# A change to a kernel

A Trainium2 kernel in Tile. Each change is traced through the code before it is run; then its result is given, and at the end why.

## The inputs

From the reference program:

~~~python
D_MODEL = 1024
BATCH = 1
SEQ = 512
DEPTH = 1
D_MIX = D_MODEL
CONV_W = D_MIX // 4
LRU_W = (D_MIX - CONV_W) // 2
GLA_V = D_MIX - CONV_W - LRU_W
CONV_K = 31
LRU_CONV_K = 4
LRU_BLOCKS = 6
LRU_BW = LRU_W // LRU_BLOCKS
LRU_C = 8.0
GLA_HEADS = 4
GLA_DV = GLA_V // GLA_HEADS
GLA_DK = GLA_DV // 2
GLA_RANK = 16
GLA_TAU = 16.0
GLA_CHUNK = 64
IN_WIDTH = 2 * CONV_W + 2 * LRU_W + 2 * GLA_HEADS * GLA_DK + GLA_V + GLA_RANK + GLA_V
N_GROUPS = 4
EXPERTS_PER_GROUP = 4
TOP_K = 2
D_EXPERT = D_MODEL // 2
EPS = 1e-6
DEPTH_2 = 2
GRID_W = 64
NA_HEADS = 8
NA_HEAD_DIM = 64
NA_WIN_ROWS = 8
NA_WIN_COLS = 16
NA_QCOL_BLOCK = NA_WIN_COLS
NA_KCOL_BLOCK = 2 * NA_WIN_COLS
SW_HEADS = 8
SW_KV_HEADS = 2
SW_HEAD_DIM = 64
SW_WINDOW = 128
SW_BLOCK = 128
REL_BUCKETS = 32
REL_MAX_DIST = 128
D_FF = 2816
N_BRANCHES = 2
NEG = -1e30
NA_WIDTH = NA_HEADS * NA_HEAD_DIM
SW_Q_WIDTH = SW_HEADS * SW_HEAD_DIM
SW_KV_WIDTH = SW_KV_HEADS * SW_HEAD_DIM
_drawn_inputs = setup_inputs
def setup_inputs(seed=0):
    out = dict(first_inputs(seed))
    for name, value in second_inputs(seed + 1).items():
        if name != "x":
            out[name + "_2"] = value
    return out
def setup_inputs(seed=0):
    import zlib
    import numpy as np
    out = dict(_drawn_inputs(seed))
    spreads = {}
    factors = {'g_mix': 6.214,
     'conv_dw_b': 7.455,
     'conv_ln_g': 8.0,
     'conv_ln_b': 8.0,
     'lru_conv_b': 6.082,
     'lru_b_a': 8.0,
     'lru_b_i': 8.0,
     'gla_b_gate': 8.0,
     'gla_norm_g': 8.0,
     'g_ffn': 5.124,
     'b_route_group': 8.0,
     'b_route_expert': 8.0,
     'mix_norm_2': 4.49,
     'b_gate_2': 8.0,
     'na_q_norm_2': 8.0,
     'na_k_norm_2': 8.0,
     'na_rpb_2': 5.418,
     'sw_q_norm_2': 8.0,
     'sw_k_norm_2': 8.0,
     'sw_sink_2': 8.0,
     't5_rel_table_2': 8.0}
    for name, (base, spread) in spreads.items():
        noise = np.random.default_rng([zlib.crc32(name.encode()), seed]).standard_normal(out[name].shape)
        drawn = base * np.exp(spread * noise) if base else spread * noise
        out[name] = __import__('jax').numpy.asarray(drawn.astype(out[name].dtype))
    for name, factor in factors.items():
        out[name] = (out[name] * factor).astype(out[name].dtype)
    return out
~~~

## The kernel

This version passes the check below. Parts that the changes do not touch are left out, as marked.

~~~python
import itertools
import math
from contextlib import ExitStack
import numpy as np
import concourse.bacc as bacc
import concourse.bass as bass
import concourse.tile as tile
from concourse import mybir
from concourse.bass_utils import run_bass_kernel_spmd
F32 = mybir.dt.float32
F32R = mybir.dt.float32r
I32 = mybir.dt.int32
AF = mybir.ActivationFunctionType
OP = mybir.AluOpType
AX = mybir.AxisListType
PSUM = bass.MemoryType.PSUM
DRAM = bass.MemoryType.DRAM
EPS = 1e-6
NEG = -1e30
P = 128
S = 512
D = 1024
KT = D // P
MT, MR, MB = 23, 4, 4
ORDER = "c0 q1 v l0 q0 r1 c1 r2 r2 r1 g r0 w l2 l1 r0 k w o"
NL = 3
FF = 22
FH = 11
def _ap(a, off, dims):
    return bass.AP(tensor=a.tensor, offset=a.offset + off, ap=[list(d) for d in dims])
class K:
    def __init__(self, ctx, tc, A):
        self.tc, self.nc, self.A = tc, tc.nc, A
        pool = lambda name, bufs, **kw: ctx.enter_context(tc.tile_pool(name=name, bufs=bufs, **kw))
# ... lines 35 to 42 left out
        self.ident = self.const([P, P], "ident")
        nc.gpsimd.memset(self.ident, 0.0)
        nc.gpsimd.affine_select(self.ident, self.ident, pattern=[[1, P]], compare_op=OP.not_equal,
                                fill=1.0, base=0, channel_multiplier=-1)
# ... lines 47 to 54 left out
    def nm(self, s):
        self.n += 1
        return f"{s}{self.n}"
    def const(self, shape, name, dt=F32):
        return self.cpool.tile(shape, dt, name=name, tag=name)
    def phase(self, ctx, name, tiles, raws=0):
        self.tpool = ctx.enter_context(self.tc.tile_pool(name=name, bufs=1, reuse_waits="tile"))
        self.tbufs, self.raws, self.nraw = tiles, raws, 0
        return self.tpool
    def t(self, dt=F32, name="t"):
        return self.tpool.tile([P, 512], dt, name=self.nm(name), tag="t", bufs=self.tbufs)
    def after(self, *ins):
        ctx = ExitStack()
        for i in ins:
            ctx.enter_context(self.tc.issue_after(i.ins))
        return ctx
    def xt(self, dt=F32):
        return self.xpool.tile([P, 512], dt, name=self.nm("x"), tag="x", bufs=13)
    def small(self, shape, name, dt=F32, bufs=4):
        return self.spool.tile(shape, dt, name=self.nm(name), tag=name, bufs=bufs)
    PS = {"mm": 2, "s": 2, "pt": 2, "o": 2}
    live = {}
    def free(self, tag, n=1):
        self.live[tag] -= n
    def ps(self, tag, held=False):
        if held:
            self.live[tag] = self.live.get(tag, 0) + 1
        return self.pspool.tile([P, 512], F32, name=self.nm(tag), tag=tag, bufs=self.PS[tag])
    def weights(self, src, width=2048):
        return self.convert(self.raw(src, width), width)
    def convert(self, raw, width=2048):
        nc = self.nc
        hi = self.wpool.tile([P, 2048], F32R, name=self.nm("hi"), tag="hi", bufs=3)
        lo = self.wpool.tile([P, 2048], F32R, name=self.nm("lo"), tag="lo", bufs=3)
        nc.scalar.copy(hi[:, :width], raw[:, :width])
        nc.vector.tensor_tensor(lo[:, :width], raw[:, :width], hi[:, :width].bitcast(F32), op=OP.subtract)
        return hi, lo
    def raw(self, src, width=2048):
        n = self.nraw % (3 + self.raws)
        self.nraw += 1
        pool, bufs = (self.wpool, 3) if n < 3 else (self.tpool, self.raws)
        raw = pool.tile([P, 2048], F32, name=self.nm("raw"), tag="raw", bufs=bufs)
        self.nc.sync.dma_start(raw[:, :width], src)
        return raw
    def mm3(self, out, lhs, rhs, first, last):
        mm = self.nc.tensor.matmul
        mm(out, lhsT=lhs[0], rhs=rhs[0], start=first, stop=False)
        mm(out, lhsT=lhs[0], rhs=rhs[1], start=False, stop=False)
        mm(out, lhsT=lhs[1], rhs=rhs[0], start=False, stop=last)
# ... lines 104 to 128 left out
class Interleave:
    def __init__(self, k):
        self.k, self.now, self.chains, self.fills = k, 0.0, [], []
    def chain(self, gen):
        self.chains.append([self.now, None, gen])
    def fill(self, gen):
        self.fills.append(gen)
    def _step(self, c):
        try:
            v = next(c[2])
        except StopIteration:
            self.chains.remove(c)
            return
        if isinstance(v[0], str):
            c[1] = v
        else:
            self.now += v[0]
            c[0], c[1] = self.now + v[1], None
# ... lines 147 to 166 left out
    def _idle(self, ok):
        later = [c[0] for c in self.chains if ok(c)]
        assert later, "chains wait for one another's banks"
        self.now = max(self.now + 0.1, min(later))
def block2(k, x, l, out=None, first=None):
    nc, A = k.nc, k.A
    def norm_operands(g, first=None):
        hi, lo, squares = [], [], []
        ssum = None
# ... lines 176 to 190 left out
    def spread(y):
        ps = k.ps("pt")
        for t in range(4):
            nc.tensor.matmul(ps[:, P * t:P * t + P], lhsT=y[:, t:t + 1].to_broadcast([P, P]), rhs=k.ident,
                             start=True, stop=True)
        r = k.t(name="r")
        nc.scalar.copy(r, ps)
        return r
    def first_scale(squares):
        ps = k.ps("pt")
# ... lines 201 to 215 left out
    def row_scale(ssum):
        ps = k.ps("pt")
        for t in range(4):
            nc.tensor.matmul(ps[:, t:t + 1], lhsT=ssum[:, P * t:P * t + P], rhs=k.ones_d, start=True, stop=True)
        y = k.inv_sqrt(ps[:, :4], 4, "rs")
        yield y
        yield spread(y)
    def ffn(pre, final, first=None):
        hi, lo, ssum = norm_operands(k.final_g2 if first else k.g2[pre][:, l], first)
        gu, dn = A[pre + "_gu"], A[pre + "_dn"]
# ... lines 226 to 228 left out
        def evacuate(pg, pu, hid):
            g, u = k.t(name="g"), k.t(name="u")
            nc.vector.tensor_tensor(g, pg, r, op=OP.mult)
            nc.scalar.activation(g, g, AF.Silu)
            nc.vector.tensor_tensor(u, pu, r, op=OP.mult)
            nc.gpsimd.tensor_tensor(u, u, g, op=OP.mult)
            h, o = k.t(F32R, "hh"), k.t(F32R, "hl")
            nc.scalar.copy(h, u)
            nc.vector.tensor_tensor(o, u, h.bitcast(F32), op=OP.subtract)
            hid.append((h, o))
# ... lines 239 to 275 left out
    per = lambda ap: ap.rearrange("p (g r c) -> p g r c", r=8, g=8)
    def head_norm(ps, tag, r, gain, natural, done):
        z = k.t(name="z")
        if natural:
# ... lines 280 to 287 left out
        ms = k.ps("pt", True)
# ... lines 289 to 294 left out
        ms = k.ps("pt", True)
# ... lines 296 to 301 left out
    def softmax_tail(p, lo, hi, nmx, sm, col):
        nc.scalar.activation(p[:, lo:hi], p[:, lo:hi], AF.Exp, bias=nmx[:, col:col + 1],
                             accum_out=sm[:, col:col + 1])
    def na_bias(h):
        raw = k.tpool.tile([P, 272], F32, name=k.nm("braw"), tag="braw", bufs=2)
        nc.gpsimd.dma_start(raw, k.na_src[l * 8 + h].rearrange("j r c n -> (j r c) n"))
        b = k.tpool.tile([P, 3, 4, 8, 8], F32, name=k.nm("bna"), tag="bna", bufs=2)
        for ty, off, order in ((0, 16, ((0, 4, 0),)), (1, 8, ((0, 1, 3), (1, 4, 0))), (2, 0, ((0, 4, 0),))):
            src = raw[:, off:off + 256].rearrange("p (r s c) -> p s r c", r=8, s=4)
            for s0, s1, g0 in order:
                m = k.na_mask[:, ty, s0:s1]
                nc.gpsimd.tensor_tensor(b[:, ty, s0:s1], src[:, g0:g0 + s1 - s0],
                                        m[:, :, None, :].to_broadcast([P, s1 - s0, 8, 8]), op=OP.add)
        return b.rearrange("p t s r c -> p t (s r c)")
    def transposed(grp, evac):
        pt = k.ps("pt", True)
        for a, src in enumerate(grp):
            nc.tensor.transpose(pt[:, P * a:P * a + P], src, k.ident)
        w = P * len(grp)
        pT = k.t(name="pT")
        (nc.scalar.copy if evac else nc.vector.tensor_copy)(pT[:, :w], pt[:, :w])
        k.free("pt")
        return pT
    def na_head(h, q, kk, vt, b, po, done):
        half = slice(64 * (h % 2), 64 * (h % 2) + 64)
        mx, sm = k.small([P, 4], "mx"), k.small([P, 4], "sm")
# ... lines 328 to 379 left out
    def split(ps, view=None):
        h, o = k.t(F32R, "oh"), k.t(F32R, "ol")
        if view is None:
            nc.scalar.copy(h, ps)
            nc.vector.tensor_tensor(o, ps, h.bitcast(F32), op=OP.subtract)
        else:
            src = nat(ps)
            nc.scalar.copy(per(h), src)
            nc.vector.tensor_tensor(per(o), src, per(h.bitcast(F32)), op=OP.subtract)
        return h, o
    def sw_head(hq, q, kk, vt, po, done):
        g = hq // 4
        half = slice(64 * g, 64 * g + 64)
        b = k.tpool.tile([P, 384], F32, name=k.nm("bsw"), tag="bsw", bufs=2)
# ... lines 394 to 432 left out
    def mix():
        hi, lo, ssum = norm_operands(k.g2["mix"][:, l])
        W = A["win2"]
# ... lines 436 to 439 left out
        def proj(blk, j):
            assert k.live.get("mm", 0) < k.PS["mm"]
            ps = k.ps("mm", True)
            for i in range(KT):
                c = slice((j * KT + i) * P, (j * KT + i + 1) * P)
                k.mm3(ps, (blk[0][:, c], blk[1][:, c]), (hi[i], lo[i]), i == 0, i == KT - 1)
                if i == 3:
                    yield 2.6
            st["ps"] = ps
            yield 2.6
        def heads(i, q, kk, vals, res, head, args, view):
            yield "o", 1
            po = k.ps("o", True)
            left = [2]
            def done():
                left[0] -= 1
                if not left[0]:
                    res[i] = split(po, view)
                    k.free("o")
            for a in args:
                yield from head(*a, po, done)
        def na_ready(i):
            if ("q", i) in st and ("k", i) in st:
                bias = [na_bias(h) for h in (2 * i, 2 * i + 1)]
                il.chain(heads(i, None, None, None, ona, na_head,
                               [(h, st["q", i], st["k", i], vt, b) for h, b in zip((2 * i, 2 * i + 1), bias)], None))
        def sw_ready(i):
            if ("sq", i) in st and "sk" in st and "sv" in st:
                il.chain(heads(i, None, None, None, osw, sw_head,
                               [(hq, st["sq", i], st["sk"], st["sv"]) for hq in (i, 4 + i)], "natural"))
        def put(key, ready):
            def done(z):
                st[key] = z
                ready()
            return done
        def sw_all():
            for i in range(4):
                if ("sq", i) in st and not st.get(("swd", i)) and "sk" in st and "sv" in st:
                    st["swd", i] = True
                    sw_ready(i)
        def values(vn):
            yield 0, 0.8
            yield "pt", 1
            pt = k.ps("pt", True)
            for n in range(4):
                nc.tensor.transpose(pt[:, P * n:P * n + P], vn[:, P * n:P * n + P], k.ident)
            vs = k.t(name="v")
            nc.scalar.copy(vs, pt)
            k.free("pt")
            st["sv"] = vs
            yield 0.5, 0.6
            sw_all()
# ... lines 492 to 562 left out
        def branch(blk, j, src):
            ps = k.ps("mm", True)
            for i in range(4):
                c = slice((4 * j + i) * P, (4 * j + i + 1) * P)
                k.mm3(ps, (blk[0][:, c], blk[1][:, c]), src[i], i == 0, i == 3)
            return ps
# ... lines 569 to 596 left out
def block2_consts(k, first):
# ... lines 598 to 628 left out
    ps = k.ps("pt")
# ... lines 630 to 632 left out
    line = k.dpool.tile([8, 512], F32, name="sw_vec", tag="sw_vec")
    nc.sync.dma_start(line, vec[:8])
    k.sw_src = k.dpool.tile([8, P, 384], F32, name="sw_src", tag="sw_src")
    nc.sync.dma_start(k.sw_src, _ap(line, 127, [[512, 8], [-1, P], [1, 384]]))
def na_windows(k):
    k.na_src = k.dpool.tile([16, 2, 8, 8, 272], F32, name="na_src", tag="na_src")
    for j in range(2):
        for c in range(8):
            k.nc.gpsimd.dma_start(k.na_src[:, j, :, c, :],
                                  _ap(k.A["na_rpb"], 255 - 8 * j - c, [[544, 16], [-32, 8], [1, 272]]))
class Block1:
    def __init__(self, k, ctx):
        self.k, self.nc, self.A = k, k.nc, k.A
        nc = self.nc
        self.vec = k.const([P, VEC_W], "vec")
        nc.scalar.dma_start(self.vec, self.A["vec"])
        self.v = {n: self.vec[:, a:a + w] for n, (a, w) in VEC.items()}
    def row(self, off, n):
        t = self.k.t(name="row")
        self.nc.gpsimd.dma_start(t[:, :n], _ap(self.A["rows"], off, [[0, P], [1, n]]))
        return t
    def mix(self):
        k, nc, A, v = self.k, self.nc, self.A, self.v
        with ExitStack() as ctx:
            self._mix(k.phase(ctx, "mix", 41))
            with self.k.tc.manual_schedule(engines={mybir.EngineType.PE}):
                self.out_project()
                self.route()
    def _mix(self, pool):
# ... lines 662 to 684 left out
        xT = []
# ... lines 686 to 693 left out
            pt = k.ps("pt")
# ... lines 695 to 700 left out
        for i in range(KT):
            if i < 3:
                raw = k.raw(A["ada0"][i])
            else:
                raw = k.wpool.tile([P, 2048], F32R, name=k.nm("ada"), tag=("hi", "lo")[i % 2], bufs=3).bitcast(F32)
# ... lines 706 to 720 left out
        hi, lo = [], []
# ... lines 722 to 732 left out
        def split2(z):
            h, o = k.t(F32R, "mh"), k.t(F32R, "ml")
            nc.scalar.mul(h, z, 0.5)
            nc.vector.scalar_tensor_tensor(o, z, 0.5, h.bitcast(F32), op0=OP.mult, op1=OP.subtract)
            return h, o
# ... lines 738 to 744 left out
        def taps(x, w, n, bias):
            u = k.t(name="u")
            nc.vector.tensor_scalar(u, x, w[:, n - 1:n], bias, op0=OP.mult, op1=OP.add)
            for d in range(n - 1, 0, -1):
                nc.vector.scalar_tensor_tensor(u[:, d:], x[:, :S - d], w[:, n - 1 - d:n - d], u[:, d:],
                                               op0=OP.mult, op1=OP.add)
            return u
        def conv_start(i, pv, pg):
            sg = k.t(name="sg")
            nc.scalar.activation(sg, pg, AF.Tanh, scale=0.5)
            nc.vector.scalar_tensor_tensor(sg, sg, 1.0, pv, op0=OP.add, op1=OP.mult)
            k.free("mm", 2)
            u = taps(sg, whalf[:, 31 * i:31 * i + 31], 31, v["conv_b"][:, i:i + 1])
            us.append(u)
            if len(us) == 2:
                il.chain(conv_norm())
# ... lines 761 to 763 left out
            pmn = k.ps("pt", True)
# ... lines 765 to 775 left out
            ps = k.ps("pt", True)
# ... lines 777 to 784 left out
            ps = k.ps("pt", True)
# ... lines 786 to 816 left out
        def lru_x(i, ps):
            x3 = k.t(name="x3")
            nc.scalar.copy(x3, ps)
            k.free("mm")
            xc = taps(x3, v["lru_cw"][:, 4 * i:4 * i + 4], 4, v["lru_cb"][:, i:i + 1])
            il.chain(lru(i, xc))
        def lru_y(i, ps):
            y, w, th = k.t(name="y"), k.t(name="w"), k.t(name="th")
            nc.scalar.activation(w, ps, AF.Square)
            nc.scalar.copy(y, ps)
            k.free("mm")
            nc.vector.tensor_scalar(w, w, 0.044715, 1.0, op0=OP.mult, op1=OP.add)
            nc.gpsimd.tensor_tensor(w, w, y, op=OP.mult)
            nc.scalar.activation(th, w, AF.Tanh, scale=math.sqrt(2.0 / math.pi))
            nc.vector.scalar_tensor_tensor(y, th, 1.0, y, op0=OP.add, op1=OP.mult)
            gy[i] = y
# ... lines 833 to 859 left out
        states = [pool.tile([P, 7, 192], F32, name=f"st{p}", tag=f"st{p}") for p in range(2)]
# ... lines 861 to 863 left out
        gmask = pool.tile([P, 512], F32, name="gmask", tag="gmask")
# ... lines 865 to 873 left out
        def gla_in(key, ps):
            t = k.t(name="qk")
            nc.scalar.copy(t, ps)
            k.free("mm")
            qk[key] = t
            if len(qk) == 4:
                il.chain(gla())
        def out_gate(t, ps):
            th, z = k.t(name="th"), k.t(name="z")
            nc.scalar.activation(th[:, :384], ps[:, :384], AF.Tanh, scale=0.5)
            nc.vector.scalar_tensor_tensor(z[:, :384], th[:, :384], 1.0, ps[:, :384], op0=OP.add, op1=OP.mult)
            k.free("mm")
            nc.gpsimd.tensor_tensor(z[:, :384], z[:, :384], norm_g[:, :384], op=OP.mult)
            sog[t] = z
        def gla():
# ... lines 889 to 892 left out
                ps = k.ps("pt", True)
# ... lines 894 to 945 left out
                pt = k.ps("pt", True)
# ... lines 947 to 984 left out
            for t in range(4):
# ... lines 986 to 997 left out
                o, sq = k.t(name="go"), k.t(name="sq")
                nc.scalar.copy(o[:, :384], po[:, :384])
                k.free("o")
                nc.gpsimd.tensor_tensor(sq[:, :384], o[:, :384], o[:, :384], op=OP.mult)
# ... lines 1002 to 1013 left out
            for i in range(3):
                yield "pt", 1
                pt = k.ps("pt", True)
                for t in range(4):
                    nc.tensor.transpose(pt[:, P * t:P * t + P], oo[t][:, P * i:P * i + P], k.ident)
                mixed[5 + i] = split2(pt)
                k.free("pt")
                yield 0.5, 0
        def mm_free():
            return k.live.get("mm", 0) < k.PS["mm"]
        def fm(blk, j):
            assert mm_free()
            ps = k.ps("mm", True)
            for i in range(KT):
                c = slice((j * KT + i) * P, (j * KT + i + 1) * P)
                k.mm3(ps, (blk[0][:, c], blk[1][:, c]), (hi[i], lo[i]), i == 0, i == KT - 1)
            return ps
        def tm(blks, t):
            assert mm_free()
            ps = k.ps("mm", True)
            for i in range(KT):
                wh, wl = blks[i // 4]
                c = slice((i % 4) * 384, (i % 4 + 1) * 384)
                tk = slice(P * t, P * t + P)
                k.mm3(ps[:, :384], (hi[i][:, tk], lo[i][:, tk]), (wh[:, c], wl[:, c]), i == 0, i == KT - 1)
            return ps
        W, WT = A["win_fm"], A["win_tm"]
        def conv(i):
            with k.after(*((last_a, last_v) if i else ())):
                blk = k.weights(W[i])
            pv = fm(blk, 0)
            yield 5.2
            pg = fm(blk, 1)
            conv_start(i, pv, pg)
            yield 5.2
        def qk_in(i):
            with k.after(last_a, last_v):
                blk = k.weights(W[2 + i])
            for j, n in enumerate("qk"):
                gla_in((n, i), fm(blk, j))
                yield 5.2
        def v_in():
            blks = [k.weights(WT[i], 1536) for i in range(2)]
            for t in range(4):
                ps = tm(blks, t)
                o = k.t(name="vt")
                nc.scalar.copy(o[:, :384], ps[:, :384])
                k.free("mm")
                vt.append(o)
                yield 3.9
        def lru_in(b):
            blk = k.weights(W[4 + b])
            for j in range(2):
                n = 2 * b + j
                (lru_y if n > 2 else lru_x)(n % 3, fm(blk, j))
                yield 5.2
        def gates():
            blks = [k.weights(WT[i], 1536) for i in range(2, 4)]
            for t in range(4):
                out_gate(t, tm(blks, t))
                yield 3.9
        with k.after(last_p):
            na_windows(k)
        def consts():
            block2_consts(k, self)
            yield 0
        self.rows, self.cact = {}, cact
        parts = {"c0": conv(0), "c1": conv(1), "q0": qk_in(0), "q1": qk_in(1), "v": v_in(), "l0": lru_in(0),
                 "l1": lru_in(1), "l2": lru_in(2), "g": gates(), "k": consts(), "w": self.router(), "o": self.out_first(mixed)}
        for i, n in enumerate(("gt1", "sh2", "g2")):
            parts[f"r{i}"] = self.ada_row(n)
        step = lambda g: (yield next(g))
        for n in ORDER.split():
            il.fill(parts[n] if ORDER.split().count(n) == 1 else step(parts[n]))
        il.run()
        self.mixed = mixed
    def ada_sum(self, ps, raw, kt, stop=True):
        self.nc.tensor.matmul(ps, lhsT=self.cact[:, kt:kt + 1].to_broadcast([P, P]), rhs=raw, start=kt == 0,
                              stop=stop and kt == KT - 1)
    def ada_row(self, name):
        k, nc, A = self.k, self.nc, self.A
        s = ("gt1", "sh2", "g2").index(name)
        self.rows[name] = []
        for h in range(2):
# ... lines 1098 to 1111 left out
    def gt2_row(self):
        k, nc, A = self.k, self.nc, self.A
        self.gt2 = [k.ps("s") for _ in range(2)]
        def load(n):
            raws = [k.t(name="ada") for _ in range(4)]
            for i, raw in enumerate(raws):
                nc.sync.dma_start(raw, A["ada1"][6 + n // 2, n % 2][:, 512 * i:512 * i + 512])
            return raws
# ... lines 1120 to 1124 left out
        for n in range(4):
            for i, raw in enumerate(raws.pop(0)):
                self.ada_sum(self.gt2[n // 2], raw, 4 * (n % 2) + i, False)
                if i == 3 and n < 2:
                    raws.append(load(n + 2))
                yield
            if n % 2:
                nc.tensor.matmul(self.gt2[n // 2], lhsT=k.ones[0:1, :], rhs=bias[n // 2][0:1], start=False, stop=True)
                yield
    def router(self):
        k, nc = self.k, self.nc
        line = k.dpool.tile([2, D], F32, name="row2", tag="row2")
        for j, n in enumerate(("g2", "sh2")):
            for h in range(2):
                nc.gpsimd.dma_start(line[j:j + 1, 512 * h:512 * h + 512], self.rows[n][h][0:1])
# ... lines 1140 to 1149 left out
        ps = k.ps("o", True)
# ... lines 1151 to 1154 left out
    def out_first(self, mixed):
        k = self.k
        self.out_blks = [k.weights(self.A["wout"][0, q]) for q in range(2)]
        self.out_ps = [k.ps("mm", True) for _ in range(2)]
        todo = list(range(KT))
        while todo:
            i = next((i for i in todo if mixed[i]), None)
            if i is None:
                yield None
                continue
            todo.remove(i)
            for t, ps in enumerate(self.out_ps):
                self.out_mm(ps, mixed[i], i, t, len(todo) == KT - 1, not todo)
            yield 1.3
        k.free("mm", 2)
    def out_mm(self, ps, z, i, t, first, last):
        tk, c = slice(P * t, P * t + P), slice((i % 4) * 512, (i % 4 + 1) * 512)
        self.k.mm3(ps, [a[:, tk] for a in z], [a[:, c] for a in self.out_blks[i // 4]], first, last)
    def out_project(self):
        k, nc, A, x, mixed, rows = self.k, self.nc, self.A, self.x, self.mixed, self.rows
        v = nc.vector
        ss = k.small([P, 8], "ss", bufs=2)
        self.hrows = k.dpool.tile([S, D], F32, name="moe_h", tag="moe_h")
# ... lines 1178 to 1181 left out
        def turned(t, h):
            pt = k.ps("pt")
            for i in range(4):
                nc.tensor.transpose(pt[:, P * i:P * i + P], x[t][h][:, P * i:P * i + P], k.ident)
            xT = k.t(name="hT")
            nc.scalar.copy(xT, pt)
            return xT
        def logits(t, h, xT):
            ps = pl[:, 80 * h + 20 * t:80 * h + 20 * t + 20]
            for i in range(4):
                nc.tensor.matmul(ps, lhsT=xT[:, P * i:P * i + P], rhs=self.wroute[:, 4 * h + i, :], start=i == 0,
                                 stop=i == 3)
            return ps
        def norm(t):
            s1 = k.small([P, 1], "s1")
            v.tensor_tensor(s1, ss[:, 2 * t:2 * t + 1], ss[:, 2 * t + 1:2 * t + 2], op=OP.add)
            return k.inv_sqrt(s1, 1, "r1", scale=1.0 / D)
        def store(t, h, z):
            nc.gpsimd.dma_start(self.hrows[P * t:P * t + P, 512 * h:512 * h + 512], z)
        todo, xT = [], []
        for n in range(9):
            h, t = divmod(n, 4)
            if n < 2:
                ps = self.out_ps[n]
            elif n < 8:
                if t == 0:
                    self.out_blks = [k.weights(A["wout"][h, q]) for q in range(2)]
                ps = k.ps("mm")
            for i in range(KT):
                if 1 < n < 8:
                    self.out_mm(ps, mixed[i], i, t, i == 0, i == KT - 1)
                elif n == 8 and i < 3:
                    next(self.spare)
                if n == 2 and i in (2, 4) or n > 2 and i == (2 if n < 8 else 1):
                    xT.append(turned(*todo[len(xT)]))
                if n == 2 and i in (5, 7) or n > 2 and i == (5 if n < 8 else 2):
                    prev = todo.pop(0)
                    pr = logits(*prev, xT.pop(0))
                    if prev[1]:
                        u = prev[0]
# ... lines 1222 to 1230 left out
            if n == 4:
                next(self.spare)
            if n == 5:
                self.ahead = [k.raw(A["moe"][0, b]) for b in range(3)]
# ... lines 1235 to 1242 left out
        for j in range(2):
            nc.scalar.activation(z[j], x[3][j], AF.Identity, scale=r)
        def last(j):
            for n, op in (("g2", OP.mult), ("sh2", OP.add)):
                (nc.gpsimd, v)[j].tensor_tensor(z[j], z[j], rows[n][j], op=op)
            store(3, j, z[j])
        self.last_rows = last
    def route(self):
        k, nc, A = self.k, self.nc, self.A
# ... lines 1252 to 1254 left out
        def spare(n):
            for _ in range(n):
                next(self.spare)
        sets = lg.rearrange("p t (g e) -> p (t g) e", e=4)
        one, other = (sets[:, :, None, :] if j else sets[:, :, :, None] for j in range(2))
        one, other = (a.to_broadcast([P, 20, 4, 4]) for a in (one, other))
        above, same = (k.t(name="set")[:, :320].rearrange("p (s a b) -> p s a b", a=4, b=4) for _ in range(2))
        place = k.small([P, 4, 5, 4], "place", bufs=1)
        v.tensor_tensor(same, other, one, op=OP.is_equal)
        v.tensor_tensor(above, other, one, op=OP.is_gt)
        v.tensor_tensor(same, same, self.earlier[:, None, :, :].to_broadcast([P, 20, 4, 4]), op=OP.mult)
        v.tensor_tensor(above, above, same, op=OP.add)
# ... lines 1267 to 1282 left out
        pr = k.ps("o")
        nc.tensor.matmul(pr[:, :80], lhsT=k.ones, rhs=prefix.rearrange("p t e -> p (t e)"), start=True, stop=False)
        nc.tensor.matmul(pr[:, :64], lhsT=self.before, rhs=an.rearrange("p t e -> p (t e)"), start=False, stop=True)
        self.last_rows(0)
        self.last_rows(1)
# ... lines 1288 to 1297 left out
        spare(1)
        self.index = self.tokens_of(self.rank)
        for _ in self.spare:
            pass
# ... lines 1302 to 1304 left out
        v.tensor_copy(self.most, mx)
        first = self.first[:, None, :].to_broadcast([P, 4, 16])
        v.tensor_tensor(tmp, eo, both(first), op=OP.mult)
        v.tensor_reduce(j8(self.ebase), tmp, axis=AX.X, op=OP.add)
        m = c8("m12")
# ... lines 1310 to 1331 left out
    def tokens_of(self, rank):
        k, nc = self.k, self.nc
        ps = k.ps("o")
        for j in range(2):
            sel = k.t(F32R, "sel")
            for t in range(4):
                c = slice(P * t, P * t + P)
                nc.vector.tensor_scalar(sel[:, c], self.slots, rank[:, 4 * j + t:4 * j + t + 1], None, op0=OP.is_equal)
                nc.tensor.matmul(ps[:, :16], lhsT=sel[:, c], rhs=self.teo[:, j, t, :],
                                 start=j == 0 and t == 0, stop=j == 1 and t == 3)
        idx = k.small([P, 16], "index", I32, bufs=4)
        nc.vector.tensor_copy(idx, ps[:, :16])
        return idx
    def gather(self, idx):
        k, nc = self.k, self.nc
        rows = k.tpool.tile([P, D], F32, name=k.nm("xg"), tag="rows", bufs=MB)
        nc.gpsimd.indirect_dma_start(out=rows, out_offset=None, in_=self.hrows,
                                     in_offset=bass.IndirectOffsetOnAxis(ap=idx, axis=0))
        return rows
    def turn(self, rows):
        k, nc = self.k, self.nc
        xe = []
        for g in range(2):
            pt = k.ps("pt")
            for i in range(4):
                nc.tensor.transpose(pt[:, P * i:P * i + P], rows[:, 512 * g + P * i:512 * g + P * i + P], k.ident)
            h, o = k.t(F32R, "xh"), k.t(F32R, "xl")
            nc.scalar.copy(h, pt)
            nc.vector.tensor_tensor(o, pt, h.bitcast(F32), op=OP.subtract)
            xe.append((h, o))
        return xe
    def gate_up(self, xe, weights):
        k, nc = self.k, self.nc
        pg, pu = k.ps("mm"), k.ps("s")
        for i in range(KT):
            c = slice(P * (i % 4), P * (i % 4) + P)
            x = [a[:, c] for a in xe[i // 4]]
            for ps in (pg, pu):
                k.mm3(ps, x, weights(), i == 0, i == KT - 1)
        g = k.t(name="g")
        nc.scalar.activation(g, pg, AF.Silu)
        nc.vector.tensor_tensor(g, pu, g, op=OP.mult)
        return g
    def down(self, g, weights):
        k, nc = self.k, self.nc
        pt = k.ps("pt")
        for f in range(4):
            nc.tensor.transpose(pt[:, P * f:P * f + P], g[:, P * f:P * f + P], k.ident)
        h, o = k.t(F32R, "hh"), k.t(F32R, "hl")
        nc.scalar.copy(h, pt)
        nc.vector.tensor_tensor(o, pt, h.bitcast(F32), op=OP.subtract)
        po = [k.ps("o") for _ in range(2)]
        for f in range(4):
            fs = slice(P * f, P * f + P)
            for q in range(2):
                k.mm3(po[q], (h[:, fs], o[:, fs]), weights(), f == 0, f == 3)
        return po
    def rows_of(self, po):
        y = self.k.tpool.tile([P, D], F32, name=self.k.nm("y"), tag="rows", bufs=MB)
        for q in range(2):
            self.nc.vector.tensor_tensor(y[:, 512 * q:512 * q + 512], po[q], self.rows["gt2"][q], op=OP.mult)
        return y
    def moe(self):
        with ExitStack() as ctx:
            self.k.phase(ctx, "moe", MT, MR)
            self._moe()
    def moe_consts(self):
        k, nc = self.k, self.nc
        self.before = k.const([P, P], "before")
        nc.gpsimd.affine_select(self.before, k.ones, pattern=[[1, P]], compare_op=OP.is_gt, fill=0.0, base=0,
                                channel_multiplier=-1)
        self.slots = k.const([P, P], "slots")
        nc.gpsimd.iota(self.slots, pattern=[[1, P]], base=0, channel_multiplier=0, allow_small_or_imprecise_dtypes=True)
        self.first = k.const([P, 16], "first")
        nc.gpsimd.iota(self.first, pattern=[[P, 16]], base=0, channel_multiplier=0, allow_small_or_imprecise_dtypes=True)
        self.tok = k.const([P, 4], "tok")
        nc.gpsimd.iota(self.tok, pattern=[[P, 4]], base=0, channel_multiplier=1, allow_small_or_imprecise_dtypes=True)
        self.earlier = k.const([P, 4, 4], "earlier")
        nc.gpsimd.affine_select(self.earlier, k.ones[:, :16].rearrange("p (a b) -> p a b", a=4), pattern=[[1, 4], [-1, 4]],
                                compare_op=OP.is_gt, fill=0.0, base=0, channel_multiplier=0)
        self.brow = k.const([P, 20], "brow")
        nc.gpsimd.dma_start(self.brow, _ap(self.A["rows"], ROW_ROUTE, [[0, P], [1, 20]]))
    def _moe(self):
        k, nc, W = self.k, self.nc, self.A["moe"]
        self.rows["gt2"] = []
        for h in range(2):
            o = k.t(name="gt2")
            nc.scalar.copy(o, self.gt2[h])
            self.rows["gt2"].append(o)
        order = []
        for e in range(17):
            order += [(e, b) for b in range(4) if e < 16] + [(e - 1, b) for b in (4, 5) if e]
        raws, ready = self.ahead, []
        k.nraw = len(raws)
        todo = iter(order[len(raws):])
        def load(n):
            raws.extend(k.raw(W[b]) for b in itertools.islice(todo, n))
        def convert():
            ready.append(k.convert(raws.pop(0)))
            load(1)
        def stream():
            for _ in order:
                if not ready:
                    convert()
                w = ready.pop(0)
                for j in range(4):
                    yield [a[:, 512 * j:512 * j + 512] for a in w]
        weights = stream().__next__
        self.y = k.dpool.tile([16 - NL, P, D], F32, name="moe_y", tag="moe_y")
        load(MR)
        for _ in range(2):
            convert()
        self.more()
        rows = {e: self.gather(self.index[:, e:e + 1]) for e in range(2)}
        xe, g = {0: self.turn(rows.pop(0))}, {}
        self.late, self.xT = [], []
        add = self.combine(self.rank, NL)
        for e in range(17):
            if e < 14:
                rows[e + 2] = self.gather(self.index[:, e + 2:e + 3])
            if e < 16:
                g[e] = self.gate_up(xe.pop(e), weights)
            if e < NL:
                self.late_slots(e)
            if e < 15:
                xe[e + 1] = self.turn(rows.pop(e + 1))
            if e > 16 - NL:
                next(add, None)
            if e:
                po = self.down(g.pop(e - 1), weights)
                if e <= 16 - NL:
                    nc.gpsimd.dma_start(self.y[e - 1], self.rows_of(po))
                else:
                    self.late_rows(e - 17 + NL, po)
                if e > 16 - NL:
                    next(add, None)
            if e == 15:
                for i in range(KT):
                    self.residual(i)
                    for n in range(NL - 1):
                        self.late_sum(n, i)
    def late_slots(self, n):
        k, nc = self.k, self.nc
        e = 16 - NL + n
        def wide(cols):
            ps = k.ps("pt")
            for t in range(4):
                nc.tensor.matmul(ps[:, P * t:P * t + P], lhsT=cols[:, t, e:e + 1].to_broadcast([P, P]), rhs=k.ident,
                                 start=True, stop=True)
            return ps
        rank = wide(self.late_rank)
        one = k.t(name="one")
        nc.vector.tensor_scalar(one, rank, 1.0, self.tok[:, 0:1], op0=OP.subtract, op1=OP.is_equal)
        o = k.xt(F32R) if n == NL - 1 else k.t(F32R, "slots")
        nc.scalar.copy(self.grouped(o), self.natural(one))
        w = k.small([P, 1], "slotw", bufs=NL)
        nc.vector.tensor_tensor_reduce(one, wide(self.late_w), one, 1.0, 0.0, OP.mult, OP.add, w)
        self.late.append([o, w])
    natural = staticmethod(lambda a: a.rearrange("p (r g c) -> p r g c", g=8, r=8))
    grouped = staticmethod(lambda a: a.rearrange("p (g r c) -> p r g c", g=8, r=8))
    def late_rows(self, n, po):
        k, nc = self.k, self.nc
        tile = k.xt if n == NL - 1 else k.t
        for q in range(2):
            y, h, o = k.t(name="y"), tile(F32R), tile(F32R)
            nc.vector.scalar_tensor_tensor(y, po[q], self.late[n][1], self.rows["gt2"][q], op0=OP.mult, op1=OP.mult)
            nc.scalar.copy(h, y)
            nc.vector.tensor_tensor(o, y, h.bitcast(F32), op=OP.subtract)
            self.late[n].append((h, o))
    def late_sum(self, n, i):
        ps = self.k.ps("pt")
        c = slice(P * (i % 4), P * (i % 4) + P)
        for j, a in enumerate(self.late[n][2 + i // 4]):
            self.nc.tensor.matmul(ps, lhsT=a[:, c], rhs=self.late[n][0], start=j == 0, stop=j == 1)
        self.nc.vector.tensor_tensor(self.xT[i], self.xT[i], ps, op=OP.add)
    def residual(self, i):
        k, nc = self.k, self.nc
        pt = k.ps("pt")
        for t in range(4):
            nc.tensor.transpose(pt[:, P * t:P * t + P], self.x[t][i // 4][:, P * (i % 4):P * (i % 4) + P], k.ident)
        o = k.xt()
        (nc.scalar.copy if i % 2 else nc.vector.tensor_copy)(self.grouped(o), self.natural(pt))
        self.xT.append(o)
    def arrive(self, i):
        self.late_sum(NL - 1, i)
    def combine(self, rank, late=0):
        k, nc = self.k, self.nc
        v = nc.vector
        c8 = lambda n, dt=F32: k.small([P, 8], n, dt, bufs=2)
        slot, w, i, sloti = c8("slot"), c8("wk"), c8("in"), c8("sloti", I32)
        v.tensor_scalar(slot, rank, 0.0, float(P - 1), op0=OP.max, op1=OP.min)
        v.tensor_tensor(i, slot, rank, op=OP.is_equal)
        if late:
            v.scalar_tensor_tensor(i, self.ebase, float(P * (16 - late)), i, op0=OP.is_lt, op1=OP.mult)
        v.tensor_tensor(w, self.w, i, op=OP.mult)
        v.tensor_tensor(slot, slot, self.ebase, op=OP.add)
        v.tensor_tensor(slot, slot, i, op=OP.mult)
        v.tensor_copy(sloti, slot)
        y = self.y.rearrange("e p d -> (e p) d")
        def fetch(t):
            both = []
            for j in range(2):
                b = k.tpool.tile([P, D], F32, name=k.nm("yg"), tag="rows", bufs=MB)
                nc.gpsimd.indirect_dma_start(out=b, out_offset=None, in_=y, in_offset=bass.IndirectOffsetOnAxis(
                    ap=sloti[:, 4 * j + t:4 * j + t + 1], axis=0))
                both.append(b)
            return both
        def add(t, both):
            for h in range(2):
                xt = self.x[t][h]
                c = slice(512 * h, 512 * h + 512)
                for j in range(2):
                    v.scalar_tensor_tensor(xt, both[j][:, c], w[:, 4 * j + t:4 * j + t + 1], xt, op0=OP.mult, op1=OP.add)
        ahead = 2 if late else 1
        got = [fetch(t) for t in range(ahead)]
        yield
        for t in range(4):
            add(t, got.pop(0))
            if t + ahead < 4:
                got.append(fetch(t + ahead))
            if t == 1:
                yield
    def more(self):
        k, nc, A, tc = self.k, self.nc, self.A, self.k.tc
        tab = k.dpool.tile([P, 16], I32, name="index", tag="index")
        more_y = k.dpool.tile([16, P, D], F32, name="more_y", tag="more_y")
        most = nc.values_load(self.most[0:1, 0:1], min_val=0, max_val=S)
        W = A["moe"]
        def weights(e):
            for b in range(6):
                for j in range(4):
                    raw, hi, lo = k.t(name="mraw"), k.t(F32R, "mhi"), k.t(F32R, "mlo")
                    nc.sync.dma_start(raw, W[bass.ds(e, 1), b].rearrange("o p n -> (o p) n")[:, 512 * j:512 * j + 512])
                    nc.scalar.copy(hi, raw)
                    nc.vector.tensor_tensor(lo, raw, hi.bitcast(F32), op=OP.subtract)
                    yield hi, lo
        with tc.If(most > P):
            first, self.y = self.y, more_y
            for b in range(1, 4):
                rank = k.small([P, 8], "rankb", bufs=1)
                nc.vector.tensor_scalar(rank, self.rank, float(-P * b), None, op0=OP.add)
                nc.gpsimd.dma_start(tab, self.tokens_of(rank))
                with tc.For_i(0, 16, 1) as e:
                    idx = k.small([P, 1], "idx1", I32, bufs=1)
                    nc.gpsimd.dma_start(idx, tab[:, bass.ds(e, 1)])
                    w = weights(e)
                    nxt = lambda: next(w)
                    y = self.rows_of(self.down(self.gate_up(self.turn(self.gather(idx)), nxt), nxt))
                    nc.gpsimd.dma_start(more_y[bass.ds(e, 1)].rearrange("o p n -> (o p) n"), y)
                for _ in self.combine(rank):
                    pass
            self.y = first
def _tiles(w, cols):
    kk = w.shape[0] // P
    return w.reshape(kk, P, -1)[:, :, cols].transpose(1, 0, 2)
def _feat(v):
    v = np.asarray(v)
    v = v.reshape(*v.shape[:-1], -1, P)
    return np.ascontiguousarray(np.moveaxis(v, -1, 0))
def _buckets():
    rel = np.arange(-255, 256)
    nb, exact = 16, 8
    n = np.abs(rel)
    large = exact + (np.log(np.maximum(n, 1) / exact) / np.log(128 / exact) * (nb - exact)).astype(np.int32)
    large = np.minimum(large, nb - 1)
    return ((rel > 0) * nb + np.where(n < exact, n, large)).astype(np.int32)
VEC, VEC_W = {}, 0
# ... lines 1599 to 1602 left out
ROW_G_FFN, ROW_NORM_G, ROW_ROUTE, ROW_N = 4096, 5120, 5504, 5524
# ... lines 1604 to 1613 left out
    slot = lambda c0, h, g: np.concatenate([c0 + 48 * h + ar(48), g])
# ... lines 1615 to 1652 left out
def pack2(a):
    o = {}
    L = 2
    for pre in ("ffn1", "ffn2"):
        g, u, d = (a[f"{pre}_w_{n}_2"] for n in ("gate", "up", "down"))
        gu = np.stack([g, u], 0).reshape(2, L, KT, P, FF, P).transpose(1, 4, 3, 2, 0, 5)
        o[pre + "_gu"] = np.ascontiguousarray(gu).reshape(L, FF, P, 2048)
# ... lines 1660 to 1695 left out
    mask = np.zeros((P, 3, 4, 8), np.float32)
    for ty, (cb, ks, order) in enumerate(((0, 0, (0, 1, 2, 3)), (1, 8, (3, 0, 1, 2)), (3, 32, (0, 1, 2, 3)))):
        col = 16 * cb + qc
        st = np.clip(col - 8, 0, 48)
        for s, g in enumerate(order):
            kc = ks + 8 * g + ar(8)
            ok = (kc[None] >= st[:, None]) & (kc[None] < st[:, None] + 16)
# ... lines 1703 to 1712 left out
def build(tc, A, out):
    with ExitStack() as ctx:
        k = K(ctx, tc, A)
        b = Block1(k, ctx)
        b.mix()
        b.moe()
        k.phase(ctx, "block2", 41)
        x = b.xT
        block2(k, x, 0, first=b)
        block2(k, x, 1, out)
def kernel(**inputs):
    a = {n: np.asarray(v) for n, v in inputs.items()}
    args = {**pack1(a), **pack2(a)}
    nc = bacc.Bacc("TRN2", target_bir_lowering=False, num_devices=1)
    A = {n: nc.dram_tensor(f"in_{n}_dram", v.shape, mybir.dt.from_np(v.dtype), kind="ExternalInput").ap()
         for n, v in args.items()}
    out = nc.dram_tensor("out_0_dram", (KT, P, S), F32, kind="ExternalOutput").ap()
    with tile.TileContext(nc) as tc:
        build(tc, A, out)
    r = run_bass_kernel_spmd(nc, [{f"in_{n}_dram": v for n, v in args.items()}], core_ids=[0])
    o = r.results[0]["out_0_dram"].reshape(D, 8, 8, 8).transpose(2, 1, 3, 0)
    return np.ascontiguousarray(o).reshape(1, S, D)
~~~

## The check

Each version is built for the chip and then run in the instruction-level simulator with its race detector on. The run must end, and the outputs must be finite and agree with the reference within bounds. A version can fail by a data race, a semaphore race, a deadlock, NaN or inf, wrong values, a read of memory that it has not written, or a refusal by the build. The simulator fills memory that was never written with NaN and refuses most reads of bytes that still belong to an earlier tile. Tile gives a tile its slot at its first write; tiles of one tag take their slots in the order in which the code first writes them, while other ready work may be reordered; a deadlock over slots is found when the kernel is built.

## Change 1, to the kernel above

~~~diff
--- before.py
+++ after.py
@@ -1420,7 +1420,8 @@
             self.rows["gt2"].append(o)
         order = []
         for e in range(17):
-            order += [(e, b) for b in range(4) if e < 16] + [(e - 1, b) for b in (4, 5) if e]
+            here = [(e, b) for b in range(4) if e < 16], [(e - 1, b) for b in (4, 5) if e]
+            order += here[e == 15] + here[e != 15]
         raws, ready = self.ahead, []
         k.nraw = len(raws)
         todo = iter(order[len(raws):])
@@ -1446,30 +1447,33 @@
         xe, g = {0: self.turn(rows.pop(0))}, {}
         self.late, self.xT = [], []
         add = self.combine(self.rank, NL)
-        for e in range(17):
-            if e < 14:
-                rows[e + 2] = self.gather(self.index[:, e + 2:e + 3])
-            if e < 16:
-                g[e] = self.gate_up(xe.pop(e), weights)
-            if e < NL:
-                self.late_slots(e)
-            if e < 15:
-                xe[e + 1] = self.turn(rows.pop(e + 1))
-            if e > 16 - NL:
-                next(add, None)
-            if e:
-                po = self.down(g.pop(e - 1), weights)
-                if e <= 16 - NL:
-                    nc.gpsimd.dma_start(self.y[e - 1], self.rows_of(po))
-                else:
-                    self.late_rows(e - 17 + NL, po)
+        def down(e):
+            po = self.down(g.pop(e), weights)
+            if e < 16 - NL:
+                nc.gpsimd.dma_start(self.y[e], self.rows_of(po))
+            else:
+                self.late_rows(e - 16 + NL, po)
+        with k.tc.manual_schedule(engines={mybir.EngineType.PE}):
+            for e in range(17):
+                if e < 14:
+                    rows[e + 2] = self.gather(self.index[:, e + 2:e + 3])
+                if e == 15:
+                    down(14)
+                if e < 16:
+                    g[e] = self.gate_up(xe.pop(e), weights)
+                if e < NL:
+                    self.late_slots(e)
+                if e < 15:
+                    xe[e + 1] = self.turn(rows.pop(e + 1))
                 if e > 16 - NL:
                     next(add, None)
-            if e == 15:
-                for i in range(KT):
-                    self.residual(i)
-                    for n in range(NL - 1):
-                        self.late_sum(n, i)
+                if e == 16:
+                    for i in range(4):
+                        self.residual(i)
+                if e not in (0, 15):
+                    down(e - 1)
+            for i in range(4, KT):
+                self.residual(i)
     def late_slots(self, n):
         k, nc = self.k, self.nc
         e = 16 - NL + n
@@ -1483,7 +1487,10 @@
         one = k.t(name="one")
         nc.vector.tensor_scalar(one, rank, 1.0, self.tok[:, 0:1], op0=OP.subtract, op1=OP.is_equal)
         o = k.xt(F32R) if n == NL - 1 else k.t(F32R, "slots")
-        nc.scalar.copy(self.grouped(o), self.natural(one))
+        if n == NL - 1:
+            nc.scalar.copy(self.grouped(o), self.natural(one))
+        else:
+            nc.scalar.copy(o, one)
         w = k.small([P, 1], "slotw", bufs=NL)
         nc.vector.tensor_tensor_reduce(one, wide(self.late_w), one, 1.0, 0.0, OP.mult, OP.add, w)
         self.late.append([o, w])
@@ -1498,22 +1505,25 @@
             nc.scalar.copy(h, y)
             nc.vector.tensor_tensor(o, y, h.bitcast(F32), op=OP.subtract)
             self.late[n].append((h, o))
-    def late_sum(self, n, i):
-        ps = self.k.ps("pt")
+    def late_sum(self, ps, i, first, last, start):
         c = slice(P * (i % 4), P * (i % 4) + P)
-        for j, a in enumerate(self.late[n][2 + i // 4]):
-            self.nc.tensor.matmul(ps, lhsT=a[:, c], rhs=self.late[n][0], start=j == 0, stop=j == 1)
-        self.nc.vector.tensor_tensor(self.xT[i], self.xT[i], ps, op=OP.add)
+        for n in range(first, last + 1):
+            for j, a in enumerate(self.late[n][2 + i // 4]):
+                self.nc.tensor.matmul(ps, lhsT=a[:, c], rhs=self.late[n][0], start=start and n == first and j == 0,
+                                      stop=n == last and j == 1, skip_group_check=not start)
     def residual(self, i):
         k, nc = self.k, self.nc
         pt = k.ps("pt")
         for t in range(4):
             nc.tensor.transpose(pt[:, P * t:P * t + P], self.x[t][i // 4][:, P * (i % 4):P * (i % 4) + P], k.ident)
+        self.late_sum(pt, i, 0, NL - 2, False)
         o = k.xt()
         (nc.scalar.copy if i % 2 else nc.vector.tensor_copy)(self.grouped(o), self.natural(pt))
         self.xT.append(o)
     def arrive(self, i):
-        self.late_sum(NL - 1, i)
+        ps = self.k.ps("pt")
+        self.late_sum(ps, i, NL - 1, NL - 1, True)
+        self.nc.vector.tensor_tensor(self.xT[i], self.xT[i], ps, op=OP.add)
     def combine(self, rank, late=0):
         k, nc = self.k, self.nc
         v = nc.vector
~~~

### Trace

1. The hunks in order.
 - `order`: for e = 15 the two `down` blocks of expert 14 come before the four `gate_up` blocks of expert 15.
 - Main loop of `_moe`: wrapped in `manual_schedule` for PE. `down(14)` moves ahead of `gate_up(15)`, `next(add)` runs once per trip, `residual(0..3)` moves to trip 16 before `down(15)`, and `residual(4..7)` to after the loop. Among others, it touches tags `t`, `rows`, `x`, `pt`, `mm`, `s`, `o` and DRAM `moe_y`.
 - `late_slots`: for n = 0, 1 the slot matrix stays in natural column order.
 - `late_sum`/`residual`: the late matmuls of n = 0, 1 go into the transposes' bank `pt` with start=False.
 - `arrive`: the sum of n = 2 is spelled out with its own bank.

2. Does the weight stream still match its consumers? `here[e == 15] + here[e != 15]` gives, for e = 0, `here[0] + here[1]` = (0,0..3). For e = 7 it gives (7,0..3),(6,4),(6,5). For e = 15 it gives `here[1] + here[0]` = (14,4),(14,5),(15,0..3). For e = 16 it gives an empty list plus (15,4),(15,5). Consumers: trip 15 calls `down(14)` then `gate_up(15)`; trip 16 calls `down(15)`. Each block is four 512-wide pieces; `gate_up` takes 16 pieces and `down` takes 8. The stream agrees, and `self.ahead` (blocks 0..2 of expert 0) is still its head.

3. Are the late indices and the y stores right? `down(12)` in trip 13 passes `e < 16 - NL` = 13 and stores `self.y[12]`, the last of 13 rows. `down(13)` calls `late_rows(0)`, `down(14)` calls `late_rows(1)`, and `down(15)` calls `late_rows(2)`. These are the former numbers.

4. Is `self.x` complete when it is transposed? `combine` yields after the first fetches and again after t = 1. Trip 14 fetches t = 0, 1, after y[12] has been stored in trip 13. Trip 15 adds t = 0, 1 and fetches 2, 3; trip 16 adds 2, 3 and ends. `if e == 16: ... self.residual(i)` stands after that `next`. The dependency holds. The `rows` tag needs four slots in trip 14 (two fetches of two), and the gathered row 15 has already been turned.

5. Does the `t` tag (23) hold? Around `late_rows(1)` in trip 15, gt2 takes 2, slots 2, xe[15] 4, late[0] rows 4, `down`'s h and o 2, and late[1] with y 6, which makes 20. g[14] is released by its transposes. At `down(15)`, gt2 2, slots 2, late rows 8, g 1, h and o 2, and y 2 make 17. There is room.

6. Do the column orders agree? `pt` in `residual` is natural, and the copy writes `grouped(o)` from `natural(pt)`, so slots for n = 0, 1 must be natural, which `nc.scalar.copy(o, one)` gives. For n = 2, `arrive` adds into the grouped xT, and that slot matrix stays grouped. Consistent.

7. Do the late matmuls really add in `pt`? Four `nc.tensor.transpose(pt[:, P * t:...])` go into one bank, then matmuls with `start=False` cover all 512 columns. The Trainium skill's PSUM page states that a `first_mm` write clears the written bits of the entire bank over its quadrants, and that packing several such transposes is safe only because nothing accumulates afterwards. If each transpose carries that flag, after t = 3 only columns 384..511 have their bits set, and the first late matmul overwrites columns 0..383, losing the residual. The flag that the builder's `transpose` passes is not printed. If it starts each write, as a stand-alone transpose into a reused bank needs for a clean state, xT would be finite and wrong.

8. Does the `x` tag (13) hold with the new order? `xt` has `bufs=13`. The lines creating `self.x` are left out, so their pool needs an argument. `self.x[t][h]` is eight [P,512] fp32 tiles, 2 KiB each. They are used in `moe`, after the phase pool `mix` has closed, so they are likely not in that pool. Could they be constants outside `xpool`? During `mix` the visible sums per partition are: raw, hi and lo 9 x 8192 = 73728; xpool 13 x 2048 = 26624; `t` 41 x 2048 = 83968; states 2 x 5376 = 10752; gmask 2048. That is 197120 bytes. Eight more tiles add 16384, giving 213504, already above the about 208 KiB that the skill's SBUF page gives as usable, before ident, vec and the small tiles. So the eight tiles are in `xpool`.

9. First writes of tag `x`, in order: x 8, the slot matrix of n = 2 (trip 2) 1, then residual 0..3 take 4. That makes 13, all slots full. Residuals 0..3 are the last readers of `x[t][0]`, so four slots come free. `late_rows(2)` in `down(15)` then writes h, o, h, o: four tiles of `k.xt`, taking exactly those four. Held now: slot matrix 1, xT[0..3] 4, late[2] 4, `x[t][1]` 4, again 13. The first nine of these are read later by `arrive`, in block 2.

10. What does `residual(4)` do then? It transposes from `x[t][1]` into a `pt` bank and adds the late sums; its copy into `o = k.xt()` then needs a fourteenth slot. A slot comes only from `x[t][1]`, which residual 7's transposes still read (i = 4..7 all use `x[t][4 // 4]` = `x[t][1]`, columns 0..127 up to 384..511). `residual(5)` takes the second `pt` bank. `residual(6)` needs `pt` freed by residual 4's copy, which waits for the slot; residual 7 stands behind residual 6. So copy 4 waits for transpose 7, transpose 7 waits for `pt`, and `pt` waits for copy 4. That is a cycle.

11. Was the cycle there in the version before? It ran residual 0..7 before `late_rows(2)`: residual 4..7 took the slots of `x[t][0]`, and `late_rows(2)` then took those of `x[t][1]`. No copy waited for a later transpose. The new order hands the `x[t][0]` slots to `late_rows(2)` instead, and first writes of a tag keep code order, so reordering of other work cannot break the cycle.

12. `arrive` uses its own `pt` with start=True on its first matmul and a VectorE add with one PSUM input. That is legal.

13. Weighing: the slot cycle in tag `x` holds for every schedule and would be met while slots are assigned, before any value is computed. The overwritten residual columns of step 7 would be second. The remaining doubt is the left-out allocation of `self.x`, which the byte sum ties to `xpool`; were it elsewhere, wrong values would be expected. The forecast is a deadlock found at build.

Verdict before the run: it deadlocks (chance of passing: 4 in 100).

### Result

The version deadlocked.

~~~text
DeadlockException: Deadlock detected!
Tile hi1417_6402 (needed by I-6404, InstTensorCopy from kernel.py::89) is waiting for a slot of tag 'hi' of pool 'w' (bufs=3); all of that tag's slots are held by hi1376_6119, hi1381_6175, hi1407_6334.
Tile pt1339_6010 (needed by I-6011, InstMatmult from kernel.py::1518) is waiting for a slot of tag 'pt' of pool 'ps' (bufs=2); all of that tag's slots are held by pt1335_5988, pt1337_5999.
Tile x1336_5997 (needed by I-5998, InstTensorCopy from kernel.py::1521) is waiting for a slot of tag 'x' of pool 'x' (bufs=13); all of that tag's slots are held by x1313_5898, x1315_5909, x1317_5920, x1319_5931, x1330_5977, x1331_5978, x1333_5983, x1334_5984, x5_98, x6_100, x7_102, x840_3822, x8_104.
Tile raw1446_6604 (needed by I-6605, InstDMACopy from kernel.py::97) is waiting for a slot of tag 'raw' of pool 'w' (bufs=3); all of that tag's slots are held by raw1416_6400, raw1426_6468, raw1436_6536.
If the tiles on a line above must be live at the same time, raise bufs= for their tag or give some of them another tag.
  line 1740, in kernel: with tile.TileContext(nc) as tc:
~~~

## Trying a fix

Steps 9 and 10 found it. `x1336_5997` is residual 4's copy, all 13 `x` slots being held; `pt1335_5988` and `pt1337_5999` are the banks of residuals 4 and 5, and `pt1339_6010` is residual 6's. Residuals 4 to 7 must claim `x` slots before `late_rows(2)`.

~~~diff
--- before.py
+++ after.py
@@ -1450,4 +1450,7 @@
         def down(e):
             po = self.down(g.pop(e), weights)
+            if e == 15:
+                for i in range(4, KT):
+                    self.residual(i)
             if e < 16 - NL:
                 nc.gpsimd.dma_start(self.y[e], self.rows_of(po))
@@ -1473,6 +1476,4 @@
                 if e not in (0, 15):
                     down(e - 1)
-            for i in range(4, KT):
-                self.residual(i)
     def late_slots(self, n):
         k, nc = self.k, self.nc
~~~

The order of matmuls and transposes stays as changed. Residuals 4 to 7 now take the four slots of `x[t][0]`, and `late_rows(2)` takes those of `x[t][1]` after residual 7, so 13 suffice; its two `o` banks merely stay held longer. The risk is step 7: if every transpose starts a group, the late matmuls overwrite columns 0..383 and the values come out wrong. That doubt is about even. Chance of passing: 50 in 100.

The patched version gave wrong values.

~~~text
output 0 (1, 512, 1024): relative error 1.260e+00 (under 2e-2 is asked for); farthest at (0, 382, 160): -18.001569747924805 for 21.59064483642578
~~~

### A second try, on top of the first

The first try's cause and patch held: the deadlock is gone, and the fault that it hid shows, as step 7 feared. The error of 1.260e+00 is far above 2e-2. `residual` fills one bank with four `nc.tensor.transpose` writes, then the change's `self.late_sum(pt, i, 0, NL - 2, False)` adds to it with `start=False`. Each transpose likely starts its own write, which clears the whole bank's bits; after t = 3 only columns 384..511 are marked, so the first late matmul overwrites 0..383 and the residual is lost. A repair needs one start per bank. Plain matmuls of `self.x` against `k.ident` turn the block and accumulate; placed between late sums that open and close the full bank, they also make `skip_group_check` needless. Other transposed banks receive no later matmul.

~~~diff
--- before.py
+++ after.py
@@ -1507,16 +1507,18 @@
             nc.vector.tensor_tensor(o, y, h.bitcast(F32), op=OP.subtract)
             self.late[n].append((h, o))
-    def late_sum(self, ps, i, first, last, start):
+    def late_sum(self, ps, i, first, last, start, stop):
         c = slice(P * (i % 4), P * (i % 4) + P)
         for n in range(first, last + 1):
             for j, a in enumerate(self.late[n][2 + i // 4]):
                 self.nc.tensor.matmul(ps, lhsT=a[:, c], rhs=self.late[n][0], start=start and n == first and j == 0,
-                                      stop=n == last and j == 1, skip_group_check=not start)
+                                      stop=stop and n == last and j == 1)
     def residual(self, i):
         k, nc = self.k, self.nc
         pt = k.ps("pt")
+        self.late_sum(pt, i, 0, 0, True, False)
         for t in range(4):
-            nc.tensor.transpose(pt[:, P * t:P * t + P], self.x[t][i // 4][:, P * (i % 4):P * (i % 4) + P], k.ident)
-        self.late_sum(pt, i, 0, NL - 2, False)
+            nc.tensor.matmul(pt[:, P * t:P * t + P], lhsT=self.x[t][i // 4][:, P * (i % 4):P * (i % 4) + P], rhs=k.ident,
+                             start=False, stop=False)
+        self.late_sum(pt, i, 1, NL - 2, False, True)
         o = k.xt()
         (nc.scalar.copy if i % 2 else nc.vector.tensor_copy)(self.grouped(o), self.natural(pt))
@@ -1524,5 +1526,5 @@
     def arrive(self, i):
         ps = self.k.ps("pt")
-        self.late_sum(ps, i, NL - 1, NL - 1, True)
+        self.late_sum(ps, i, NL - 1, NL - 1, True, True)
         self.nc.vector.tensor_tensor(self.xT[i], self.xT[i], ps, op=OP.add)
     def combine(self, rank, late=0):
~~~

The first late matmul starts all 512 columns, the four identity matmuls add `x` turned, each to its 128 columns, and the matmuls of n = 1 add and stop. The order is natural throughout, and no tile is added. The identity products are fp32, as in `spread`. What remains is a refusal of the fp32 and float32r mix in one group, or a further value fault elsewhere in the change; neither looks likely. Chance of passing: 86 in 100.

The patched version passed the check.

The first run confirms the slot order by itself: the build ended and wrong values came next. The second run (not on a chip) confirms its hunks only together; removing `skip_group_check` was not tested alone. The patch cures both faults. It gives up transpose mode in `residual`, and `late_rows(2)` now waits for residual 7's reads. "must claim" is too strict: more slots would also do. "A repair needs one start per bank" is likewise too strict: late sums in a bank of their own, added by VectorE as before the change, would avoid the fault too. "Other transposed banks receive no later matmul" is shown for printed lines only and guesses at the rest.

## Why change 1 failed

Slots of a tag are taken at first write, in code order, as the check's rules state. Before the change all eight residuals came ahead of `late_rows(2)`, so no copy waited for a transpose behind it.

The second fault was one of written bits. By the Trainium skill's page "PSUM — Partial Sum Buffer", a write that starts a group clears the bits of its whole bank over its quadrants, and a later write without a start overwrites where the bit is clear. Before the change `late_sum` had a bank of its own and VectorE did the addition, so nothing accumulated on the transposes.

On a chip. The build stops while the instructions are being ordered, so no program exists and nothing reaches a chip.

The trace in hindsight. Steps 8 to 11 decided the build failure, and they hold. Step 8 inferred the pool of `self.x` from a byte sum because its allocation is left out; the holders `x5` to `x8` of pool `x` settle that doubt.

Step 7 named the second fault. The build stopped before values existed, and the first try's run then gave wrong values. The flags of `transpose` are still not printed, but the patched version changed only how the bank is started and summed, and it passed. That places the fault in the sum in that bank; that each transpose carries the flag stays inferred. There one late matmul starts the whole bank, and the four matmuls against `k.ident` and the remaining late ones add to it.

To carry over. When a change moves the allocations of one tag past each other, list that tag's live tiles at each first write, and check that no copy waits for a slot whose last reader stands later in the code behind a PSUM bank that the copy itself must free. When a change makes matmuls add into a bank that transposes filled, check that no start in that bank and quadrant falls between a write and a later matmul that must add to it.
